# A change to a kernel

A Trainium2 kernel in raw Bass. Each change is traced through the code before it is run; then its result is given, and at the end why.

## The inputs

From the reference program:

~~~python
D_MODEL = 1024
BATCH = 1
SEQ = 1024
DEPTH = 2
CHUNK = 64
Q_BLOCK = 128
EPS = 1e-6
A_HEADS = D_MODEL // 128
A_HEAD_DIM = 64
A_V_DIM = 2 * A_HEAD_DIM
B_HEAD_DIM = 64
B_Q_HEADS = D_MODEL // B_HEAD_DIM
B_KV_HEADS = 4
B_GROUP = B_Q_HEADS // B_KV_HEADS
WINDOW = 128
WINDOW_CHUNKS = WINDOW // CHUNK
D_FF = 4 * D_MODEL
N_A = (DEPTH + 1) // 2
N_B = DEPTH - N_A
kernel_name = "yoco_diffattn_swa_sink_alibi_trunk"
_drawn_inputs = setup_inputs
def setup_inputs(seed: int = 0) -> dict:
    key = jax.random.key(seed)
    ks = jax.random.split(key, 24)
    f32 = jnp.float32
    res_scale = (2.0 * DEPTH) ** -0.5
    def nrm(k, shape, scale):
        return jax.random.normal(k, shape, f32) * scale
    def gain(k, shape):
        return 1.0 + 0.05 * jax.random.normal(k, shape, f32)
    a_qkv_out = 2 * A_HEADS * 2 * A_HEAD_DIM + A_HEADS * A_V_DIM
    return {
        "x": jax.random.normal(ks[0], (BATCH, SEQ, D_MODEL), f32),
        "attn_norm_g": gain(ks[1], (DEPTH, D_MODEL)),
        "mlp_norm_g": gain(ks[2], (DEPTH, D_MODEL)),
        "a_w_qkv": nrm(ks[3], (N_A, D_MODEL, a_qkv_out), D_MODEL ** -0.5),
        "a_q_norm_g": gain(ks[4], (N_A, A_HEAD_DIM)),
        "a_k_norm_g": gain(ks[5], (N_A, A_HEAD_DIM)),
        "a_lambda_q1": nrm(ks[6], (N_A, A_HEAD_DIM), 0.1),
        "a_lambda_k1": nrm(ks[7], (N_A, A_HEAD_DIM), 0.1),
        "a_lambda_q2": nrm(ks[8], (N_A, A_HEAD_DIM), 0.1),
        "a_lambda_k2": nrm(ks[9], (N_A, A_HEAD_DIM), 0.1),
        "a_subln_g": gain(ks[10], (N_A, A_V_DIM)),
        "a_w_o": nrm(ks[11], (N_A, A_HEADS * A_V_DIM, D_MODEL), (A_HEADS * A_V_DIM) ** -0.5 * res_scale),
        "kv_norm_g": gain(ks[12], (D_MODEL,)),
        "w_kv": nrm(ks[13], (D_MODEL, 2 * B_KV_HEADS * B_HEAD_DIM), D_MODEL ** -0.5),
        "kv_k_norm_g": gain(ks[14], (B_HEAD_DIM,)),
        "b_w_q": nrm(ks[15], (N_B, D_MODEL, B_Q_HEADS * B_HEAD_DIM), D_MODEL ** -0.5),
        "b_q_norm_g": gain(ks[16], (N_B, B_HEAD_DIM)),
        "b_sinks": nrm(ks[17], (N_B, B_Q_HEADS), 1.0),
        "b_w_o": nrm(ks[18], (N_B, B_Q_HEADS * B_HEAD_DIM, D_MODEL), (B_Q_HEADS * B_HEAD_DIM) ** -0.5 * res_scale),
        "mlp_w_up": nrm(ks[19], (DEPTH, D_MODEL, D_FF), D_MODEL ** -0.5),
        "mlp_w_down": nrm(ks[20], (DEPTH, D_FF, D_MODEL), D_FF ** -0.5 * res_scale),
    }
def setup_inputs(seed=0):
    import zlib
    import numpy as np
    out = dict(_drawn_inputs(seed))
    spreads = {}
    factors = {'a_q_norm_g': 3.183,
     'a_k_norm_g': 2.784,
     'a_lambda_q1': 5.37,
     'a_lambda_k2': 8.0,
     'kv_norm_g': 7.11,
     'kv_k_norm_g': 8.0,
     'b_q_norm_g': 8.0,
     'b_sinks': 8.0}
    for name, (base, spread) in spreads.items():
        noise = np.random.default_rng([zlib.crc32(name.encode()), seed]).standard_normal(out[name].shape)
        drawn = base * np.exp(spread * noise) if base else spread * noise
        out[name] = __import__('jax').numpy.asarray(drawn.astype(out[name].dtype))
    for name, factor in factors.items():
        out[name] = (out[name] * factor).astype(out[name].dtype)
    return out
~~~

## The kernel

This version passes the check below. Parts that the changes do not touch are left out, as marked.

~~~python
from contextlib import ExitStack
import concourse.bass as bass
import numpy as np
from concourse import mybir
ALU = mybir.AluOpType
ACT = mybir.ActivationFunctionType
F32 = mybir.dt.float32
F32R = mybir.dt.float32r
I32 = mybir.dt.int32
AX_X = mybir.AxisListType.X
P = 128
D = 1024
S = 1024
KC = D // P
NB = S // P
HALF = S // 2
NH = D // P
HD = 64
# ... lines 19 to 22 left out
EPS = 1e-6
LAM0 = 0.8 - 0.6 * float(np.exp(-0.3 * 0))
# ... lines 25 to 34 left out
LOWEST = -3.0e38
EARLY = (7, 3)
O_STEP = 4
CONSTS = 18
# ... lines 39 to 88 left out
def refill_at(k):
    steps = (1, 2, 4, 5, 6, 7, 8, 8, 9, 10, 11, 11, 12, 13)
    return [(s, h) for s in range(SLICES) for h in range(14) if 7 * (NU + 4 * s - 1) + steps[h] == k]
def trunk(nc, io):
    ctx = ExitStack()
    with ctx:
        def sb(name, shape, dt=F32, scope=ctx):
            return scope.enter_context(nc.sbuf_tensor(name, shape, dt))
        def sem(name):
            return ctx.enter_context(nc.semaphore(name))
        ident = sb("ident", [P, P])
        ones = sb("ones", [P, P])
        gains = sb("gains", [P, 5, KC])
        heads64 = sb("heads64", [P, 8])
        gsub = sb("gsub", [P, 1])
        lam_in = sb("lam_in", [HD, 4])
        lam_pr = sb("lam_pr", [HD, 2])
        lam_e = sb("lam_e", [P, 2])
        neg_lam = sb("neg_lam", [P, 1])
        sink_col = sb("sink_col", [16, 1])
        sink_dg = sb("sink_dg", [16, 16])
        sinks = sb("sinks", [P, 16])
        slopes = sb("slopes", [P, NH + 16])
        k_gain = sb("k_gain", [P, NH])
        msq = sb("msq", [P, NB])
        row_r = sb("row_r", [P, NB])
        row_r2 = sb("row_r2", [P, NB])
        chain_v = sb("chain_v", [P, 8])
        chain_s = sb("chain_s", [P, NB * KVH], I32)
        chain_t = sb("chain_t", [P, 2, NB])
# ... lines 119 to 125 left out
        scope_q.close()
        scope = ExitStack()
# ... lines 128 to 133 stand in the diff
        kT_hi = [sb(f"kT_hi{i}", [P, S], F32R, scope) for i in range(2)]
        kT_lo = [sb(f"kT_lo{i}", [P, S], F32R, scope) for i in range(2)]
        qT_hi = sb("qT_hi", [P, S], F32R, scope)
        qT_lo = sb("qT_lo", [P, S], F32R, scope)
        wT_hi = sb("wT_hi", [P, NB, P], F32R, scope)
        wT_lo = sb("wT_lo", [P, NB, P], F32R, scope)
# ... lines 140 to 149 stand in the diff
        pb = [sb(f"pb{i}", [P, GRP, 256], F32, scope) for i in range(2)]
        scope.close()
        xop01 = sb("xop01", [P, 7, 2, 2, HALF], F32R)
        scope = ExitStack()
# ... lines 154 to 156 left out
        scope = ExitStack()
# ... lines 158 to 167 left out
        a_hi = sb("a_hi", [P, KC, S], F32R)
        a_lo = sb("a_lo", [P, KC, S], F32R)
        scope = ExitStack()
# ... lines 171 to 188 left out
        scope = ExitStack()
# ... lines 190 to 210 left out
        pad_b = sb("pad_b", [P, 176], F32, scope)
# ... lines 212 to 217 stand in the diff
        w_quad = [sb(f"w_quad{i}", [P, 2, 4, 256], F32) for i in range(2)]
        w_op = sb("w_op", [P, 7, 2, HALF], F32R)
        w_sum = [sb(f"w_sum{i}", [P, 4, P], F32) for i in range(2)]
        ss = sb("ss", [P, S], F32)
# ... lines 222 to 226 left out
        score = [ctx.enter_context(nc.psum_tensor(f"score{i}", [P, 2 * HALF], F32)) for i in range(2)]
        proj = ctx.enter_context(nc.psum_tensor("proj", [P, HALF], F32))
        trb = [ctx.enter_context(nc.psum_tensor(f"trb{i}", [P, HALF], F32)) for i in range(2)]
        pv = ctx.enter_context(nc.psum_tensor("pv", [P, HALF], F32))
        bank = [[score[i][:, HALF * h:HALF * (h + 1)] for h in range(2)] for i in range(2)]
        x_dram = nc.dram_tensor("xT_dram", [P, KC, S], F32, kind="Internal").ap()
        u_dram = nc.dram_tensor("u_dram", [NU, P, 7, HALF], F32, kind="Internal").ap()
        const_in, made, made2, made3 = sem("const_in"), sem("made"), sem("made2"), sem("made3")
# ... lines 235 to 240 stand in the diff
        wa_hi_done, wa_lo_done, wa_read = sem("wa_hi_done"), sem("wa_lo_done"), sem("wa_read")
        qkv_ready, qkv_free, qkv_copied, sq_done, red_done = (
            sem("qkv_ready"), sem("qkv_free"), sem("qkv_copied"), sem("sq_done"), sem("red_done"))
# ... lines 244 to 280 left out
        def chunk_of(t, c, half):
            cols = slice(HALF * half, HALF * (half + 1))
            if isinstance(c, int):
                return t[:, c, cols]
# ... lines 285 to 292 stand in the diff
                head(2 * i + 2, 0, True, True, True, True)
            head(NH - 3, 1, True, True, True, True)
            head(NH - 2, 0, True, True, True, False)
            if last_head:
                last_head()
            else:
                head(NH - 1, 1, True, True, False, False)
# ... lines 300 to 334 left out
        def rsqrt_guess(dve, out, vec, n):
            v, sh = vec[:, 0:n], chain_s[:, 0:n]
            dve.drain()
            dve.tensor_scalar(sh, v.bitcast(I32), 1, None, ALU.logical_shift_right)
            dve.drain()
            return dve.tensor_scalar(out.bitcast(I32), sh, -1.0, float(0x5F3759DF), ALU.mult, ALU.add)
        def rsqrt_steps(eng, out, vec, t, n):
            v, t, half_v = vec[:, 0:n], t[:, 0, 0:n], t[:, 1, 0:n]
            for i in range(3):
                if i:
                    eng.drain()
                eng.tensor_tensor(t, out, out, ALU.mult)
                if i == 0:
                    eng.tensor_scalar(half_v, v, -0.5, None, ALU.mult)
                eng.drain()
                eng.tensor_tensor(t, t, half_v, ALU.mult)
                eng.drain()
                eng.tensor_scalar(t, t, 1.5, None, ALU.add)
                eng.drain()
                last = eng.tensor_tensor(out, out, t, ALU.mult)
            return last
        def pair_of(s, par):
            if s == 1:
                return par, slice(6 * P, 8 * P)
            return 1 - par, slice((s - 3) * P, (s - 1) * P)
        def proj_bank(n):
            return pv if isinstance(n, int) and n < 2 * NB and n % 2 == 0 else proj
        def wa_rows(part, pair, even):
# ... lines 363 to 369 stand in the diff
            return score[0][:, first + lo:first + 256]
        def uses_b(g, lag, proj_on, which):
            if isinstance(g, int) and g == 0:
# ... lines 373 to 379 left out
        def _(sp):
# ... lines 381 to 388 stand in the diff
            for i, src in enumerate((io["a_q_norm_g"][0], io["a_k_norm_g"][0], io["b_q_norm_g"][0], io["kv_k_norm_g"])):
                for half in range(2):
                    small.append((heads64[HD * half:HD * (half + 1), i:i + 1], src.rearrange("(p a) -> p a", a=1)))
# ... lines 392 to 397 left out
            def load_wa(hq, i):
                for t in range(3):
                    sp.dma_start(wa_raw[i][:, :, t, :],
# ... lines 401 to 410 stand in the diff
            with sp.Fori(1, NH) as hq:
                for i in range(4):
                    sp.wait_ge(wa_lo_done, hq * 4 + (i - 3))
                    load_wa(hq, i)
            w_out = (io["a_w_o"][0], io["b_w_o"][0])
            w_up, w_down = io["mlp_w_up"], io["mlp_w_down"]
            def segment(seg):
# ... lines 418 to 423 left out
                def load_pair(n):
                    if n < NU:
                        src = up[:, :, :, 256 * n:256 * (n + 1)]
                    else:
                        s, p = divmod(n - NU, 4)
                        src = w_down[seg][D * s:D * (s + 1), 256 * p:256 * (p + 1)].rearrange(
                            "(kp j p) n -> p j kp n", j=2, p=P)
                    for j in range(2):
                        sp.dma_start(w_quad[n % 2][:, j, :, :], src[:, j, :, :]).then_inc(wq_in[n % 2], 16)
                def load_unit(u):
                    for i in range(2):
                        for half in range(2):
                            sp.dma_start(quad[u % 2][:, TILE[i, half], :],
                                         x_dram[:, 2 * u + i, HALF * half:HALF * (half + 1)]).then_inc(quad_in[u % 2], 16)
# ... lines 438 to 444 stand in the diff
                load_wo(1)
# ... lines 446 to 599 left out
            def head(h, par, attn, tail, qkv, more):
                for s in range(NB):
                    if s % 2 == 1 and qkv:
                        pool.wait_ge(qk_rstd, h * 4 + 4 + s // 2 + 1)
                        norm_steps(rstd_qk[s // 2 % 2][:, :], chain_q[s // 2 % 2], 8)
                        v = qk2[:, s % 4 - 1:s % 4 + 1, :].rearrange("p a (b d) -> p (a b) d", d=HD)
                        pool.tensor_tensor(v, v, rstd_qk[s // 2 % 2][:, :].unsqueeze(2).to_broadcast([P, 8, HD]), ALU.mult)\
                            .then_inc(qk_normed, 1)
                    if s == 1 and tail:
                        pool.wait_ge(o_rstd, h)
                        norm_steps(rstd_o[:, :], chain_o, NB)
                        o = head_out[1 - par]
                        pool.tensor_tensor(o, o,
                                           rstd_o[:, :].unsqueeze(2).to_broadcast([P, NB, P]), ALU.mult)\
                            .then_inc(o_normed, 1)
# ... lines 615 to 734 left out
        @block.scalar
# ... lines 736 to 750 stand in the diff
                    act.wait_ge(panel_half, panel * 2 - 2)
                copy(w_hi[slot], w_raw[slot]).then_inc(w_hi_done, 1)
            def wa_split(hq, even, first=0, end=4):
                for i in range(first, end):
                    if i == 0 and (not isinstance(hq, int) or hq > 1):
                        act.wait_ge(qkv_ready, (hq - 1) * NB)
                    if isinstance(hq, int) and hq == 1 and i in (1, 2):
                        act.wait_ge(wa_read, i)
                    elif i == max(first, 1) and (not isinstance(hq, int) or hq > 0):
                        act.wait_ge(qkv_ready, hq * NB)
                    act.wait_ge(wa_in[i], hq * 48 + 48)
                    copy(wa_rows(0, i, even).rearrange("p k n -> p (k n)"),
                         wa_raw[i][:, :, :, :].rearrange("p k t n -> p (k t n)")).then_inc(wa_hi_done, 1)
            def exps(h, s, par, i):
# ... lines 765 to 767 left out
                for c, p in ((0, p0[s % 2]), (1, p1s[i])):
                    nc.scalar.activation(p[:, 0:keys], p[:, 0:keys], ACT.Exp, bias=nm_a[i][:, c:c + 1],
                                         scale=one(slopes, h),
                                         accum_out=ssum[par][:, c, s:s + 1]).then_inc(exp_done, 1)
            def high_wT(uses, s):
                for i in range(2):
                    if ("lag", s, i) in uses:
                        b, _, n = uses["lag", s, i]
                        blocks = (s - 1) % NB + 1
                        cols = P * (min(4 * i + 4, blocks) - 4 * i)
                        act.wait_ge(tr_ready, n + 1)
                        copy(wT_hi[:, 4 * i:4 * i + cols // P, :].rearrange("p a n -> p (a n)"),
                             trb[b][:, 0:cols]).then_inc(wT_hi_done, 1)
            def high_pair(uses, h, s, par):
                b, _, n = uses["pair", s]
                kp, cols = pair_of(s, par)
                act.wait_ge(tr_ready, n + 1)
                copy(qT_hi[:, cols], trb[b][:, 0:256])
                copy(kT_hi[kp][:, cols], trb[b][:, 256:512], one(k_gain, h if s == 1 else h + 1)).then_inc(pair_hi, 1)
            def last_head():
# ... lines 788 to 791 left out
                for s in range(NB):
# ... lines 793 to 797 left out
                    if s == 1:
                        act.wait_ge(red_done, NH * NB)
                        square_outputs(h * 4 - 1, 1 - par, 4)
                        act.drain()
# ... lines 802 to 811 left out
            def high_early(c):
                uses = uses_a(c + 1, True, True, c + 1 < NH - 1)
                for i in range(2):
# ... lines 815 to 823 stand in the diff
                        exps(h, s, par, 0)
                    squares = tail if s == 1 else attn and s in (3, 5)
                    if squares:
                        act.wait_ge(red_done, t + NB)
                        if s == 1:
                            square_outputs(h * 4 - 1, 1 - par, 4)
                            act.drain()
                        square_outputs(h * 4 + s // 2, 1 - par if s == 1 else par, (s - 3) % NB)
                    if s == NB - 2 and more and not attn:
                        wa_split(h + 2, par == 0, 1, 3)
                    act.wait_ge(qkv_ready, t + NB + 1)
                    if s == 0 and tail:
                        act.wait_ge(v_first_read, h)
                    rows = qkv_bank(h, s)
                    copy(v_parts[1 - par][:, s, 0, :], rows[:, 256:384], row_r[:, s:s + 1])
                    copy(qk2[:, s % 4, :], rows[:, 0:256]).then_inc(qkv_copied, 1)
                    urgent = attn and s in (5, 7)
                    if urgent:
                        high_pair(uses, h, s, par)
                    if s == NB - 1 and more:
                        wa_split(h + 2, par == 0, 1 if attn else 3, 4)
                    if squares:
                        act.drain()
                    if not isinstance(h, int) or h >= 0 or s:
                        act.wait_ge(red_done, t + NB)
                    act.wait_ge(qkv_copied, t + NB + 1)
# ... lines 850 to 856 stand in the diff
            def evac_o(uses, h):
                for i in range(2):
                    b, _, n = uses["o", i]
                    act.wait_ge(tr_ready, n + 1)
                    copy(chunk_of(oT, h, i), trb[b][:, :], gsub[:, 0:1]).then_inc(tr_free[b], 1)
            def square_outputs(count, par, b):
                act.wait_ge(pv_free, count)
                for i in range(2):
# ... lines 865 to 878 stand in the diff
                copy(wT_hi[:, 4 * i:4 * i + 4, :].rearrange("p a n -> p (a n)"), trb[b][:, :]).then_inc(wT_hi_done, 1)
            square_outputs(NH * 4, 1, NB - 2)
            evac_o(last_uses, NH - 1)
            def wb_split(job, gain):
# ... lines 883 to 885 left out
                for k in range(KC):
                    copy(wb_hi[:, k, :], wb_raw[:, k, :], gains[:, gain, k:k + 1]).then_inc(wb_hi_done, 1)
            def segment(seg):
# ... lines 889 to 892 left out
                def op_of_weights(k):
# ... lines 894 to 904 left out
                    copy(w_part(kind, 0).rearrange("p (k n) -> p k n", n=P), w_full(n, kind)).then_inc(wop_hi, 1)
# ... lines 906 to 956 left out
                def x_bank(n):
                    return score[0][:, HALF * (n % 2):HALF * (n % 2 + 1)]
# ... lines 959 to 990 left out
                def last_hi(n, t):
# ... lines 992 to 994 left out
                    cols = slice(HALF * half, HALF * (half + 1))
# ... lines 996 to 1040 left out
            def raw_and_squares(n, dst, red):
# ... lines 1042 to 1045 left out
                nc.scalar.activation(sq_b[:, :], rows, ACT.Square).then_inc(sqb_done, 1)
                copy(dst, rows).then_inc(pb_free, 1)
            act.wait_ge(ss_sum, 2)
# ... lines 1049 to 1055 stand in the diff
                     row_r[:, s:s + 1]).then_inc(vb_hi_done, 1)
            def project_rows(t, s):
                raw_and_squares(t + 2 * NB, qraw_b[s % 4][:, :], t + NB)
            def steps(g, lag, proj_on, which, more=True):
                uses = uses_b(g, lag, proj_on, which)
                for s in which:
# ... lines 1062 to 1066 left out
                    for b in range(2):
                        if ("p", s, b) in uses:
                            act.wait_ge(bm_ready[b], uses["p", s, b] + 1)
                            copy(wTb_hi[:, b, :], trb[b][:, :]).then_inc(bm_hi[b], 1)
# ... lines 1071 to 1074 left out
                    if (s >= 1 or lag) and (proj_on or s == 0):
# ... lines 1076 to 1080 left out
                        nc.scalar.activation(es_b[par][:, :], esin_b[par][:, :], ACT.Exp).then_inc(expb_done, 1)
                    if s >= 3 or lag:
# ... lines 1083 to 1085 left out
                        dst = oT[:, bass.ds(g_o * 2, 2), P * o_t:P * (o_t + 1)]
                        copy(dst, score[1][:, HALF:HALF + 256].rearrange("p (a n) -> p a n", a=2)).then_inc(ot_free, 1)
# ... lines 1088 to 1105 left out
        def _(dve):
            def low(out, full, hi, scale=None):
                if scale is None:
# ... lines 1109 to 1130 stand in the diff
                rsqrt_guess(dve, row_r[:, :], chain_v, NB)
                dve.drain()
                rsqrt_steps(dve, row_r[:, :], chain_v, chain_t, NB)
                return nc.vector.tensor_scalar(msq[:, :], chain_v[:, 0:NB], EPS, None, ALU.mult)
            def wa_split(hq, even, first=0, end=4):
                for i in range(first, end):
                    dve.wait_ge(wa_hi_done, hq * 4 + i + 1)
# ... lines 1138 to 1170 stand in the diff
                        if s == O_STEP and ("pair", s - 1) in uses:
                            low_pair(uses, h, s - 1, par)
                    for i in range(2):
                        if ("lag", s, i) in uses:
                            low_wT(uses["lag", s, i], i, (s - 1) % NB, wt_use(h, s, i))
                    if attn and s == 0:
                        maxima(h, s, 0)
                    if s % 2 and ("lag", s - 1, 0) in uses:
                        take_outputs(t - 2, 1 - par if s == 1 else par, (s - 3) % NB)
                    if s and attn:
                        row_sums(h, s - 1)
                    elif tail:
                        row_sums(h - 1, NB - 1)
                    if s == 2 and ("pair", 1) in uses and attn:
                        low_pair(uses, h, 1, par)
                    if s == 2 and tail:
                        o_factors(h, 1 - par)
                    if attn:
                        mix(h, s, par, 0)
                    if s == NB - 2 and more and not attn:
                        wa_split(h + 2, par == 0, 1, 3)
                    dve.wait_ge(qkv_copied, t + NB + 1)
                    low(v_parts[1 - par][:, s, 1, :], qkv_bank(h, s)[:, 256:384], v_parts[1 - par][:, s, 0, :],
                        row_r[:, s:s + 1])\
                        .then_inc(qkv_free, 1)
                    if not attn:
# ... lines 1197 to 1204 stand in the diff
                m = stat_m[:, 4 * (s % 2):4 * (s % 2) + 4]
                nc.vector.tensor_reduce(m, sq_a[:, :].rearrange("p (a d) -> p a d", d=HD), AX_X, ALU.add)\
# ... lines 1207 to 1212 left out
                if s % 2:
                    rsqrt_guess(dve, rstd_qk[s // 2 % 2][:, :], chain_q[s // 2 % 2], 8).then_inc(qk_rstd, 1)
            def maxima(h, s, i):
                t, keys = h * NB + s, P * (s + 1)
                for c, p in ((0, p0[s % 2]), (1, p1s[i])):
# ... lines 1218 to 1223 left out
                    nc.vector.tensor_tensor_reduce(
                        out=p[:, 0:keys], in0=score[c][:, 0:keys], in1=dist_a[:, S - keys:S],
                        scale=1.0, scalar=LOWEST, op0=ALU.add, op1=ALU.max,
                        accum_out=mx_a[i][:, c:c + 1]).then_inc(score_max, 1)
# ... lines 1228 to 1230 left out
            def mix(h, s, par, i):
# ... lines 1232 to 1234 left out
                dve.drain()
# ... lines 1236 to 1242 left out
            def low_pair(uses, h, s, par):
                b, _, n = uses["pair", s]
                kp, cols = pair_of(s, par)
# ... lines 1246 to 1249 left out
            def last_head():
# ... lines 1251 to 1269 left out
            def low_wT(use, i, block_s, wt):
                b, _, n = use
                cols = P * (min(4 * i + 4, block_s + 1) - 4 * i)
# ... lines 1273 to 1275 left out
                low(view(wT_lo), trb[b][:, 0:cols], view(wT_hi)).then_inc(tr_free[b], 1)
# ... lines 1277 to 1281 left out
            def o_factors(done, par):
# ... lines 1283 to 1286 left out
                dve.drain()
                nc.vector.scalar_tensor_tensor(out=chain_o[:, :], in0=s0sq[:, :], scalar=EPS,
                                               in1=chain_o[:, :], op0=ALU.mult, op1=ALU.add)
                rsqrt_guess(dve, rstd_o[:, :], chain_o, NB).then_inc(o_rstd, 1)
            def wt_use(h, s, i):
# ... lines 1292 to 1299 stand in the diff
            o_factors(NH, 1)
# ... lines 1301 to 1305 left out
            def segment(seg):
                def add(out, a, b):
# ... lines 1308 to 1315 left out
                def unit_lo(u, slot):
                    dve.wait_ge(op_hi, unit_splits(seg, u, slot))
                    low(x_part(slot, u, 1), quad[u % 2][:, slot, :], x_part(slot, u, 0)).then_inc(op_split, 1)
                def add_x(i):
                    u = i // 2
                    for half in range(2):
# ... lines 1322 to 1326 left out
                        add(xs[:, half, :], bank[i % 2][half], quad[u % 2][:, TILE[i % 2, half], :]).then_inc(xs_ready, 1)
                dve.wait_ge(o_split, seg * KC + EARLY[seg])
                for c in range(EARLY[seg], KC):
                    dve.wait_ge(o_split_hi, seg * (KC - EARLY[0]) + c - EARLY[seg] + 1)
                    low(a_lo[:, c, :], oT[:, c, :], a_hi[:, c, :]).then_inc(o_split, 1)
# ... lines 1332 to 1469 left out
            def steps(g, lag, proj_on, which, more=True):
                uses = uses_b(g, lag, proj_on, which)
                for s in which:
# ... lines 1473 to 1483 left out
                    if prev:
# ... lines 1485 to 1490 left out
                        for j in range(GRP):
                            nc.vector.tensor_tensor_reduce(
                                out=pb[par][:, j, lo:256], in0=score_cols(j, lo),
                                in1=bias_b[:, j, lo:256], scale=1.0, scalar=LOWEST, op0=ALU.add, op1=ALU.max,
                                accum_out=mx_b[:, j:j + 1])
# ... lines 1496 to 1506 left out
                    if (s >= 2 or lag) and (proj_on or s < 2):
# ... lines 1508 to 1510 left out
                        dve.drain()
                        nc.vector.reciprocal(rc_b[:, :], den_b[:, :])
                        dve.drain()
# ... lines 1514 to 1517 left out
                        dve.drain()
# ... lines 1519 to 1521 left out
                    if ("k", 0) in uses and s == 0:
                        for b in range(2):
                            dve.wait_ge(bm_hi[b], uses["k", b] + 1)
                            low(kTb_lo[:, HALF * b:HALF * (b + 1)], trb[b][:, :], kTb_hi[:, HALF * b:HALF * (b + 1)],
                                heads64[:, 5:6]).then_inc(bm_free[b], 1)
# ... lines 1527 to 1537 left out
        def _(pe):
            def mm(out, a, b, start, stop, **kw):
                return nc.tensor.matmul(out, a, b, start=start, stop=stop, **kw)
            def three(out, a, b, start, stop, **kw):
# ... lines 1542 to 1562 stand in the diff
            def transpose_weights(uses, s, block_s, tw):
                pe.wait_ge(mixed, tw + 1)
# ... lines 1565 to 1593 left out
            def scores(h, s, par):
                t = h * NB + s
                if s % 2 == 0:
# ... lines 1597 to 1602 stand in the diff
                    for i, (qT, kT) in enumerate(((qT_hi, kT_hi), (qT_hi, kT_lo), (qT_lo, kT_hi))):
                        for c in range(2):
                            rows = slice(HD * c, HD * (c + 1))
# ... lines 1606 to 1617 left out
            def last_head():
# ... lines 1619 to 1633 left out
            def head(h, par, attn, tail, qkv, more):
                uses = uses_a(h, attn, tail, qkv)
                last_two = None
                for s in range(NB):
# ... lines 1638 to 1641 left out
                    if lag:
                        transpose_weights(uses, s, (s - 1) % NB, t - 1)
# ... lines 1644 to 1653 stand in the diff
                                         tuple(wa_rows(part, k // 2, par == 1)[:, k % 2, :] for part in range(2)),
                                         k == 0, k == KC - 1)
                        two = isinstance(h, int) and h < 0 and s == NB - 2
# ... lines 1657 to 1662 stand in the diff
                                for i in range(3):
# ... lines 1664 to 1667 left out
                                    last_two.then_inc(wa_read, 1)
# ... lines 1669 to 1675 stand in the diff
                    if s == O_STEP and tail:
                        transpose_outputs(uses, h, 1 - par)
# ... lines 1678 to 1914 left out
    arrays, io = {}, {}
# ... lines 1916 to 1918 left out
        io[name] = nc.dram_tensor(f"in_{name}", a.shape, _mybir.dt.from_np(a.dtype), kind="ExternalInput").ap()
# ... lines 1920 to 1923 left out
~~~

## The check

Each version is built for the chip and then run in the instruction-level simulator with its race detector on. The run must end, and the outputs must be finite and agree with the reference within bounds. A version can fail by a data race, a semaphore race, a deadlock, NaN or inf, wrong values, a read of memory that it has not written, or a refusal by the build. The simulator fills memory that was never written with NaN and refuses most reads of bytes that still belong to an earlier tile.

## Change 1, to the kernel above

~~~diff
--- before.py
+++ after.py
@@ -128,6 +128,10 @@
         skip_o = sb("skip_o", [P, 5, S], F32, scope)
         wa_even = sb("wa_even", [P, 2, 2, 3 * P], F32R, scope)
         scope.close()
+        scope = ExitStack()
+        x_tok1 = sb("x_tok1", [P, 4, D], F32, scope)
+        x_stage_end = sb("x_stage3", [P, 2, HALF], F32, scope)
+        scope.close()
         xT = sb("xT", [P, KC, S])
         scope = ExitStack()
         v_parts = [sb(f"v_parts{i}", [P, NB, 2, P], F32R, scope) for i in range(2)]
@@ -140,10 +144,12 @@
         p0 = [sb(f"p0_{i}", [P, S], F32, scope) for i in range(2)]
         scope.close()
         scope = ExitStack()
-        x_tok = sb("x_tok", [P, NB, D], F32, scope)
-        x_stage = [sb(f"x_stage{i}", [P, HALF], F32, scope) for i in range(4)]
-        x_junk = sb("x_junk", [P, D], F32, scope)
+        x_tok = [sb("x_tok0", [P, 4, D], F32, scope)]
+        skip_x = sb("skip_x", [P, 6 * S], F32, scope)
+        x_stage = [sb(f"x_stage{i}", [P, 2, HALF], F32, scope) for i in range(3)]
         scope.close()
+        x_tok.append(x_tok1)
+        x_stage.append(x_stage_end)
         scope = ExitStack()
         b_hi = sb("b_hi", [P, KC, S], F32R, scope)
         vb = sb("vb", [P, NB, KVH, 2, HD], F32R, scope)
@@ -212,6 +218,12 @@
         bias_b = sb("bias_b", [P, GRP, 256], F32, scope)
         scope.close()
         scope = ExitStack()
+        skip_j0 = sb("skip_j0", [P, S], F32, scope)
+        x_junk = [sb("x_junk0", [P, D], F32, scope)]
+        skip_j1 = sb("skip_j1", [P, 10 * S], F32, scope)
+        x_junk.append(sb("x_junk1", [P, D], F32, scope))
+        scope.close()
+        scope = ExitStack()
         skip_a = sb("skip_a", [P, 8 * S], F32, scope)
         p1s = [p1, sb("p1_last", [P, S], F32, scope)]
         scope.close()
@@ -235,6 +247,7 @@
         small_mm, sinks_done, lam_exp = sem("small_mm"), sem("sinks_done"), sem("lam_exp")
         x_half_in = [sem(f"x_half_in{i}") for i in range(2)]
         x_tr, x_hi_done, x_staged, x_bank_free = sem("x_tr"), sem("x_hi_done"), sem("x_staged"), sem("x_bank_free")
+        x_staged_v, x_squared = sem("x_staged_v"), sem("x_squared")
         x_stored = [sem(f"x_stored{i}") for i in range(4)]
         row_stats, gain_in = sem("row_stats"), sem("gain_in")
         wa_in = [sem(f"wa_in{i}") for i in range(4)]
@@ -285,8 +298,11 @@
             return t[:, bass.ds(c, 1), cols].rearrange("p a n -> p (a n)")
         def one(t, c):
             return t[:, c:c + 1] if isinstance(c, int) else t[:, bass.ds(c, 1)]
-        def run_heads(eng, head, last_head=None):
-            head(-1, 1, False, False, True, True)
+        def run_heads(eng, head, last_head=None, first_head=None):
+            if first_head:
+                first_head()
+            else:
+                head(-1, 1, False, False, True, True)
             head(0, 0, True, False, True, True)
             with eng.Fori(0, 2) as i:
                 head(2 * i + 1, 1, True, True, True, True)
@@ -363,7 +379,13 @@
             if even and pair == 0:
                 return wa_even[:, part, :, :]
             return (wa_hi, wa_lo)[part][:, 2 * pair:2 * pair + 2, :]
+        def x_bank(n):
+            if n < KC:
+                return bank[n % 2][n // 2 % 2]
+            return bank[0][n % 2]
         def qkv_bank(h, s):
+            if isinstance(h, int) and h < 0 and s in (2, 3):
+                return bank[1][s - 2]
             return pv if isinstance(h, int) and h < 0 and s % 2 == 0 else proj
         def score_cols(j, lo):
             first = HALF * (j % 2) + 256 * (j // 2)
@@ -381,8 +403,11 @@
             def col(dst, src, done):
                 sp.dma_start(dst, src, allow_slow_non_contiguous=True).then_inc(done, 16)
             col(gains[:, 0, :], io["attn_norm_g"][0].rearrange("(c p) -> p c", p=P), gain_in)
-            for b in range(NB):
-                sp.dma_start(x_tok[:, b, :], io["x"][0, P * b:P * (b + 1), :]).then_inc(x_half_in[b // 4], 16)
+            def load_x(half):
+                for b in range(4):
+                    sp.dma_start(x_tok[half][:, b, :], io["x"][0, P * (4 * half + b):P * (4 * half + b + 1), :])\
+                        .then_inc(x_half_in[half], 16)
+            load_x(0)
             small = [(gains[:, i + 1, :], src.rearrange("(c p) -> p c", p=P))
                      for i, src in enumerate((io["mlp_norm_g"][0], io["mlp_norm_g"][1],
                                               io["kv_norm_g"], io["attn_norm_g"][1]))]
@@ -401,10 +426,13 @@
                                  wqkv[:, 2 * i:2 * i + 2, t, bass.ds(hq * P, P)]).then_inc(wa_in[i], 16)
             for i in range(4):
                 load_wa(0, i)
-            for n in range(2 * KC):
-                sp.wait_ge(x_staged, n + 1)
-                sp.dma_start(x_dram[:, n % KC, HALF * (n // KC):HALF * (n // KC + 1)],
-                             x_stage[n % 4][:, :]).then_inc(x_stored[n % 4], 16)
+            load_x(1)
+            for n in range(0, 2 * KC, 2):
+                sp.wait_ge(x_staged, n // 2 + 1)
+                sp.wait_ge(x_staged_v, n // 2 + 1)
+                sp.dma_start(x_dram[:, n % KC:n % KC + 2, HALF * (n // KC):HALF * (n // KC + 1)],
+                             x_stage[n // 2 % 4][:, :, :]).then_inc(x_stored[n // 2 % 4], 16)
+                col(*small.pop(0), const_in)
                 col(*small.pop(0), const_in)
             for dst, src in small:
                 col(dst, src, const_in)
@@ -438,7 +466,7 @@
                 if seg == 0:
                     sp.wait_ge(qkv_ready, NH * NB)
                     for i in range(4):
-                        sp.wait_ge(x_stored[i], 4 * 16)
+                        sp.wait_ge(x_stored[i], 2 * 16)
                 else:
                     sp.wait_ge(pb_ready, 6 * NB)
                 load_wo(0)
@@ -736,15 +764,52 @@
         def _(act):
             def copy(out, in_, scale=1.0):
                 return nc.scalar.activation(out, in_, ACT.Copy, scale=scale)
-            act.wait_ge(gain_in, 16)
-            for n in range(2 * KC):
-                half, c = divmod(n, KC)
-                act.wait_ge(x_tr, n + 1)
-                ps = bank[n % 2][n // 2 % 2]
-                copy(a_hi[:, c, HALF * half:HALF * (half + 1)], ps, gains[:, 0, c:c + 1]).then_inc(x_hi_done, 1)
-                if n >= 4:
-                    act.wait_ge(x_stored[n % 4], 16 * (n // 4))
-                copy(x_stage[n % 4][:, :], ps).then_inc(x_staged, 1)
+            act.wait_ge(made, 2)
+            copy(x_junk[0][:, 0:1], ones[:, 0:1])
+            act.drain()
+            def x_units(first, end):
+                for n in range(first, end):
+                    half, c = divmod(n, KC)
+                    act.wait_ge(x_tr, n + 1)
+                    copy(a_hi[:, c, HALF * half:HALF * (half + 1)], x_bank(n), gains[:, 0, c:c + 1]).then_inc(x_hi_done, 1)
+                    if n % 2 == 0:
+                        if n >= 8:
+                            act.wait_ge(x_stored[n // 2 % 4], 16)
+                        copy(x_stage[n // 2 % 4][:, 0, :], x_bank(n)).then_inc(x_staged, 1)
+            def x_squares(b):
+                nc.scalar.activation(x_junk[0][:, :], x_tok[b // 4][:, b % 4, :], ACT.Square,
+                                     accum_out=msq[:, b:b + 1]).then_inc(x_squared, 1)
+                act.drain()
+            def first_head():
+                def step(s):
+                    head(-1, 1, False, False, True, True, (s,))
+                act.wait_ge(gain_in, 16)
+                for i, (n0, n1) in enumerate(((0, 3), (3, 5), (5, 7), (7, 8))):
+                    x_units(n0, n1)
+                    wa_split(0, True, i, i + 1)
+                x_squares(0)
+                x_squares(1)
+                x_units(8, 12)
+                act.wait_ge(row_stats, 1)
+                step(0)
+                step(1)
+                x_units(12, 14)
+                x_squares(4)
+                x_squares(5)
+                step(2)
+                x_units(14, 16)
+                act.wait_ge(const_in, 16 * CONSTS)
+                act.wait_ge(sinks_done, 1)
+                step(3)
+                act.wait_ge(row_stats, 2)
+                step(4)
+                step(5)
+                act.wait_ge(small_mm, 1)
+                nc.scalar.activation(lam_e[:, :], score[0][:, 0:2], ACT.Exp).then_inc(lam_exp, 1)
+                step(6)
+                step(7)
+                for i in range(4):
+                    act.wait_ge(x_stored[i], 2 * 16)
             def split_panel(panel, use, slot):
                 act.wait_ge(w_in[slot], use * 16 + 16)
                 if not isinstance(panel, int) or panel >= 2:
@@ -815,9 +880,9 @@
                     b, before, _ = uses["o", i]
                     act.wait_ge(tr_free[b], before + 1)
                 copy(a_hi[:, c, :], oT[:, c, :]).then_inc(o_early_hi, 1)
-            def head(h, par, attn, tail, qkv, more):
+            def head(h, par, attn, tail, qkv, more, steps=range(NB)):
                 uses = uses_a(h, attn, tail, qkv)
-                for s in range(NB):
+                for s in steps:
                     t = h * NB + s
                     high_wT(uses, s)
                     if attn:
@@ -850,7 +915,7 @@
                     nc.scalar.activation(sq_a[:, :], qk2[:, s % 4, :], ACT.Square).then_inc(sq_done, 1)
                     if ("pair", s) in uses and not urgent:
                         high_pair(uses, h, s, par)
-                    if s == 2 and more:
+                    if s == (2 if attn else 4) and more:
                         wa_split(h + 2, par == 0, 0, 1)
                     if s == O_STEP and tail:
                         evac_o(uses, h - 1)
@@ -865,14 +930,7 @@
                     last = nc.scalar.activation(sq_a[:, P * i:P * (i + 1)], head_out[par][:, b + i, :], ACT.Square,
                                                 accum_out=oss[:, b + i:b + i + 1])
                 last.then_inc(o_squared, 1)
-            wa_split(0, True)
-            for i in range(4):
-                act.wait_ge(x_stored[i], 4 * 16)
-            act.wait_ge(small_mm, 1)
-            nc.scalar.activation(lam_e[:, :], proj[:, 0:2], ACT.Exp).then_inc(lam_exp, 1)
-            act.wait_ge(const_in, 16 * CONSTS)
-            act.wait_ge(row_stats, 1)
-            run_heads(act, head, last_head)
+            run_heads(act, head, last_head, first_head)
             for i in range(2):
                 b, _, n = last_uses["lag", 0, i]
                 act.wait_ge(tr_ready, n + 1)
@@ -1049,7 +1107,7 @@
             for s in range(NB):
                 raw_and_squares(s, kraw[:, s, :], s)
             wb_split(1, 3)
-            act.wait_ge(row_stats, 2)
+            act.wait_ge(row_stats, 4)
             for s in range(NB):
                 act.wait_ge(pb_ready, NB + s + 1)
                 copy(vb[:, s, :, 0, :], proj_bank(NB + s)[:, 0:256].rearrange("p (a d) -> p a d", d=HD),
@@ -1109,22 +1167,35 @@
                     return nc.vector.tensor_tensor(out, full, hi.bitcast(F32), ALU.subtract)
                 return nc.vector.scalar_tensor_tensor(out=out, in0=full, scalar=scale, in1=hi.bitcast(F32),
                                                       op0=ALU.mult, op1=ALU.subtract)
-            dve.wait_ge(gain_in, 16)
-            for n in range(2 * KC):
-                half, c = divmod(n, KC)
-                cols = slice(HALF * half, HALF * (half + 1))
-                dve.wait_ge(x_hi_done, n + 1)
-                dve.wait_ge(x_staged, n + 1)
-                low(a_lo[:, c, cols], bank[n % 2][n // 2 % 2], a_hi[:, c, cols], gains[:, 0, c:c + 1])\
-                    .then_inc(x_bank_free, 1)
-                if c % 2 == 0:
-                    b = n // 2
-                    dve.wait_ge(x_half_in[half], 64)
-                    if n:
-                        dve.drain()
-                    nc.vector.tensor_tensor_reduce(out=x_junk[:, :], in0=x_tok[:, b, :], in1=x_tok[:, b, :],
-                                                   scale=1.0, scalar=0.0, op0=ALU.mult, op1=ALU.add,
-                                                   accum_out=msq[:, b:b + 1])
+            def x_units(first, end):
+                for n in range(first, end):
+                    half, c = divmod(n, KC)
+                    cols = slice(HALF * half, HALF * (half + 1))
+                    if n % 2:
+                        dve.wait_ge(x_tr, n + 1)
+                        if n >= 8:
+                            dve.wait_ge(x_stored[n // 2 % 4], 16)
+                        nc.vector.tensor_copy(x_stage[n // 2 % 4][:, 1, :], x_bank(n)).then_inc(x_staged_v, 1)
+                    else:
+                        dve.wait_ge(x_staged, n // 2 + 1)
+                    dve.wait_ge(x_hi_done, n + 1)
+                    low(a_lo[:, c, cols], x_bank(n), a_hi[:, c, cols], gains[:, 0, c:c + 1]).then_inc(x_bank_free, 1)
+            def x_squares(b):
+                dve.drain()
+                nc.vector.tensor_tensor_reduce(out=x_junk[1][:, :], in0=x_tok[b // 4][:, b % 4, :],
+                                               in1=x_tok[b // 4][:, b % 4, :],
+                                               scale=1.0, scalar=0.0, op0=ALU.mult, op1=ALU.add,
+                                               accum_out=msq[:, b:b + 1])
+            def half_factors(half):
+                r, v, m = (t[:, 4 * half:4 * half + 4] for t in (row_r, chain_v, msq))
+                dve.wait_ge(x_squared, 2 * half + 2)
+                dve.drain()
+                nc.vector.tensor_scalar(v, m, 1.0 / D, EPS, ALU.mult, ALU.add)
+                rsqrt_guess(dve, r, v, 4)
+                dve.drain()
+                rsqrt_steps(dve, r, v, chain_t, 4)
+                nc.vector.tensor_scalar(m, v, EPS, None, ALU.mult)
+                dve.drain().then_inc(row_stats, 1)
             def row_factors():
                 dve.drain()
                 nc.vector.tensor_scalar(chain_v[:, 0:NB], msq[:, :], 1.0 / D, EPS, ALU.mult, ALU.add)
@@ -1138,33 +1209,62 @@
                     low(wa_rows(1, i, even).rearrange("p k n -> p (k n)"),
                         wa_raw[i][:, :, :, :].rearrange("p k t n -> p (k t n)"),
                         wa_rows(0, i, even).rearrange("p k n -> p (k n)")).then_inc(wa_lo_done, 1)
-            wa_split(0, True)
-            dve.wait_ge(const_in, 16 * CONSTS)
-            dve.wait_ge(made2, 1)
-            nc.vector.tensor_tensor(lam_pr[:, 0:1], lam_in[:, 0:1], lam_in[:, 1:2], ALU.mult)
-            nc.vector.tensor_tensor(lam_pr[:, 1:2], lam_in[:, 2:3], lam_in[:, 3:4], ALU.mult)
-            nc.vector.tensor_scalar(sink_dg[:, :], ident[0:16, 0:16], sink_col[:, 0:1], None, ALU.mult)
-            for i in range(2):
-                nc.vector.scalar_tensor_tensor(out=heads64[:, 4 + i:5 + i], in0=heads64[:, 2 * i:2 * i + 1],
-                                               scalar=HD ** -0.5, in1=heads64[:, 2 * i + 1:2 * i + 2],
-                                               op0=ALU.mult, op1=ALU.mult)
-            dve.drain()
-            nc.vector.tensor_scalar(k_gain[:, :], k_gain[:, :], heads64[:, 4:5], None, ALU.mult)
-            nc.vector.tensor_scalar(gsub[:, :], gsub[:, :], 1.0 - LAM0, None, ALU.mult).then_inc(sinks_done, 1)
-            row_factors()
-            dve.drain()
-            dve.wait_ge(lam_exp, 1)
-            nc.vector.tensor_copy(sinks[:, :], proj[:, 16:32])
-            nc.vector.tensor_tensor(neg_lam[:, :], lam_e[:, 1:2], lam_e[:, 0:1], ALU.subtract)
-            dve.drain()
-            nc.vector.tensor_scalar(neg_lam[:, :], neg_lam[:, :], -LAM0, None, ALU.add)
-            dve.drain().then_inc(row_stats, 1)
+            def constants():
+                dve.wait_ge(const_in, 16 * CONSTS)
+                dve.wait_ge(made2, 1)
+                nc.vector.tensor_tensor(lam_pr[:, 0:1], lam_in[:, 0:1], lam_in[:, 1:2], ALU.mult)
+                nc.vector.tensor_tensor(lam_pr[:, 1:2], lam_in[:, 2:3], lam_in[:, 3:4], ALU.mult)
+                nc.vector.tensor_scalar(sink_dg[:, :], ident[0:16, 0:16], sink_col[:, 0:1], None, ALU.mult)
+                for i in range(2):
+                    nc.vector.scalar_tensor_tensor(out=heads64[:, 4 + i:5 + i], in0=heads64[:, 2 * i:2 * i + 1],
+                                                   scalar=HD ** -0.5, in1=heads64[:, 2 * i + 1:2 * i + 2],
+                                                   op0=ALU.mult, op1=ALU.mult)
+                dve.drain()
+                nc.vector.tensor_scalar(k_gain[:, :], k_gain[:, :], heads64[:, 4:5], None, ALU.mult)
+                nc.vector.tensor_scalar(gsub[:, :], gsub[:, :], 1.0 - LAM0, None, ALU.mult).then_inc(sinks_done, 1)
+            def lambdas():
+                dve.wait_ge(lam_exp, 1)
+                nc.vector.tensor_copy(sinks[:, :], score[0][:, 16:32])
+                nc.vector.tensor_tensor(neg_lam[:, :], lam_e[:, 1:2], lam_e[:, 0:1], ALU.subtract)
+                dve.drain()
+                nc.vector.tensor_scalar(neg_lam[:, :], neg_lam[:, :], -LAM0, None, ALU.add)
+                dve.drain().then_inc(row_stats, 1)
+            def first_head():
+                def step(s):
+                    head(-1, 1, False, False, True, True, (s,))
+                dve.wait_ge(gain_in, 16)
+                for i, (n0, n1) in enumerate(((0, 3), (3, 5), (5, 7), (7, 8))):
+                    x_units(n0, n1)
+                    wa_split(0, True, i, i + 1)
+                x_squares(2)
+                x_squares(3)
+                half_factors(0)
+                x_units(8, 12)
+                step(0)
+                step(1)
+                x_units(12, 14)
+                dve.wait_ge(x_half_in[1], 64)
+                x_squares(6)
+                x_squares(7)
+                constants()
+                step(2)
+                x_units(14, 16)
+                step(3)
+                half_factors(1)
+                step(4)
+                step(5)
+                lambdas()
+                step(6)
+                step(7)
+                for i in range(4):
+                    dve.wait_ge(x_stored[i], 2 * 16)
+                dve.wait_ge(made3, 1)
             def split_panel(panel, use, slot):
                 dve.wait_ge(w_hi_done, panel + 1)
                 low(w_lo[slot], w_raw[slot], w_hi[slot]).then_inc(w_lo_done, 1)
-            def head(h, par, attn, tail, qkv, more):
+            def head(h, par, attn, tail, qkv, more, steps=range(NB)):
                 uses = uses_a(h, attn, tail, qkv)
-                for s in range(NB):
+                for s in steps:
                     t = h * NB + s
                     if attn and s:
                         maxima(h, s, 0)
@@ -1197,8 +1297,8 @@
                         row_sums(h, s)
                     if ("pair", s) in uses and (s in (5, 7) or not attn):
                         low_pair(uses, h, s, par)
-                    if s in (2, NB - 1) and more:
-                        wa_split(h + 2, par == 0, *((0, 1) if s == 2 else (1 if attn else 3, 4)))
+                    if s in (2 if attn else 4, NB - 1) and more:
+                        wa_split(h + 2, par == 0, *((0, 1) if s < NB - 1 else (1 if attn else 3, 4)))
             def row_sums(h, s):
                 t, hq = h * NB + s, h + 1
                 dve.wait_ge(sq_done, t + NB + 1)
@@ -1292,8 +1392,7 @@
                 block_s = (s - 1) % NB
                 before = sum(lag_banks(x) for x in range(block_s))
                 return (h - 1 if s == 0 else h) * 12 + before + i
-            dve.wait_ge(made3, 1)
-            run_heads(dve, head, last_head)
+            run_heads(dve, head, last_head, first_head)
             for i in range(2):
                 low_wT(last_uses["lag", 0, i], i, NB - 1, wt_use(NH, 0, i))
             take_outputs(NH * NB - 1, 1, NB - 2)
@@ -1542,21 +1641,23 @@
                 mm(out, a[0], b[0], start, False, **kw)
                 mm(out, a[0], b[1], False, False, **kw)
                 return mm(out, a[1], b[0], False, stop, **kw)
-            pe.wait_ge(made2, 1)
-            for n in range(2 * KC):
+            def transpose_x(n):
                 half, c = divmod(n, KC)
                 if c == 0:
                     pe.wait_ge(x_half_in[half], 64)
                 if n >= 4:
-                    pe.wait_ge(x_bank_free, n - 3)
+                    pe.wait_ge(x_bank_free, n - 3 if n < KC else n - 1)
                 for b in range(4):
-                    last = nc.tensor.transpose(bank[n % 2][n // 2 % 2][:, P * b:P * (b + 1)],
-                                               x_tok[:, 4 * half + b, P * c:P * (c + 1)], ident[:, :])
+                    last = nc.tensor.transpose(x_bank(n)[:, P * b:P * (b + 1)],
+                                               x_tok[half][:, b, P * c:P * (c + 1)], ident[:, :])
                 last.then_inc(x_tr, 1)
+            pe.wait_ge(made2, 1)
+            for n in range(KC):
+                transpose_x(n)
             def small_products():
                 pe.wait_ge(sinks_done, 1)
-                mm(proj[:, 0:2], ones[0:HD, :], lam_pr[:, :], True, True)
-                mm(proj[:, 16:32], ones[0:16, :], sink_dg[:, :], True, True).then_inc(small_mm, 1)
+                mm(score[0][:, 0:2], ones[0:HD, :], lam_pr[:, :], True, True)
+                mm(score[0][:, 16:32], ones[0:16, :], sink_dg[:, :], True, True).then_inc(small_mm, 1)
             def bank_for(b, before):
                 if not isinstance(before, int) or before > 0:
                     pe.wait_ge(tr_free[b], before)
@@ -1597,6 +1698,8 @@
                     pe.wait_ge(kT_done, h * 4 + s // 2 + 1)
                 if not isinstance(h, int) or h or s:
                     pe.wait_ge(score_max, t * 2)
+                else:
+                    pe.wait_ge(row_stats, 3)
                 q = slice(P * s, P * (s + 1))
                 for k0 in range(0, P * (s + 1), HALF):
                     k1 = min(k0 + HALF, P * (s + 1))
@@ -1644,10 +1747,8 @@
                     if qkv:
                         if not isinstance(h, int) or h >= 0:
                             pe.wait_ge(qkv_free, t + NB)
-                        elif s >= 2:
-                            pe.wait_ge(qkv_free, s - 1)
-                        elif s == 1:
-                            pe.wait_ge(row_stats, 1)
+                        elif s >= 4:
+                            pe.wait_ge(qkv_free, s - 3 if s < 6 else s - 1)
                         def chunk(k, s):
                             tok = slice(P * s, P * (s + 1))
                             return three(qkv_bank(h, s)[:, 0:384], (a_hi[:, k, tok], a_lo[:, k, tok]),
@@ -1657,6 +1758,8 @@
                         for k in range(KC if not isinstance(h, int) or h >= 0 or s < NB - 1 else 0):
                             if s == 0 and k % 2 == 0:
                                 pe.wait_ge(wa_lo_done, h * 4 + 4 + k // 2 + 1)
+                            if isinstance(h, int) and h < 0 and s in (0, 4):
+                                pe.wait_ge(x_bank_free, 2 * s + k + 1)
                             last = chunk(k, s)
                             if two and k == 3:
                                 pe.wait_ge(qkv_free, NB - 2)
@@ -1669,7 +1772,10 @@
                         if isinstance(h, int) and h < 0 and s == NB - 1:
                             last = last_two
                         last.then_inc(qkv_ready, 1)
-                        if isinstance(h, int) and h < 0 and s == 0:
+                        if isinstance(h, int) and h < 0 and s < 4:
+                            transpose_x(KC + 2 * s)
+                            transpose_x(KC + 2 * s + 1)
+                        if isinstance(h, int) and h < 0 and s == 5:
                             small_products()
                     if ("pair", s) in uses:
                         transpose_pair(uses, h, s)
~~~

### Trace

1. The hunks in order.
 - SBUF: `x_tok1` (16 KiB) and `x_stage3` (4 KiB) lie under the later `xT`. `x_tok0`, a 24 KiB skip and three 4 KiB stages lie over `v_parts`..`p0`. Two `x_junk` buffers lie under `w_quad`..`ss`.
 - Semaphores: `x_staged_v` and `x_squared` are new. `row_stats` now counts to 4, and `x_stored` ends at 32.
 - `run_heads` takes `first_head`. `x_bank` is new. `qkv_bank(-1, 2/3)` becomes `bank[1][0/1]`.
 - SP: `load_x(1)` follows the `wa` loads. There are eight paired stores with two `small.pop(0)` each.
 - ACT and DVE: x units, squares, factors, constants and the steps of head -1 are interleaved.
 - PE: transposes 8..15 sit between steps 0..3. `small_products` moves to `score[0]` after step 5. The `qkv_free` waits are changed, and the `x_bank_free` waits of steps 0 and 4 are new.

2. SBUF overlays. `x_tok1` plus `x_stage3` is 16384 + 4096 = 20480 bytes, exactly `skip_o` (5*1024*4), so `wa_even` is not touched. After `v_parts` (16 KiB), `kT_hi`, `kT_lo`, `qT_hi`, `qT_lo` reach 40 KiB, `wT_hi` 40..44, `wT_lo` 44..48, `p0` 48..56. `x_tok0` takes 0..16 and `skip_x` ends at 40, so the stages take 40..52. Does head -1 write `v_parts[0]` (0..8 KiB) over blocks 0 and 1 while they are read? ACT squares those two blocks itself and drains before `step(0)`. PE's transposes 0..7 precede `qkv_ready` 1, and the DVE `low` waits for `qkv_copied`. Blocks 2 and 3 lie under `v_parts[1]`, written in head 0. The stages meet `wT` and `p0` only after both engines wait `x_stored[i]` at 32. This closes. Other tenants of the `skip_o` area stand in left-out lines.

3. Junk buffers. `x_junk0` is at 4..8 KiB of its scope, and `x_junk1` is at 4+4+40 = 48 KiB, where `ss` later lies (16+28+4 = 48). The top at 52 KiB is no higher than `ss` already reaches. Each ACT write is followed by a drain, and each DVE write is preceded by one.

4. PSUM banks of the transposes. n=4 used `bank[0][0]`; n=8 reuses it and waits `x_bank_free` 7, needing 5. n=9 takes `bank[0][1]`, last used by n=6, and waits 8, needing 7. n=10 waits 9, which is unit 8 freed. n=15 waits 14, which is unit 13 freed. Steps 2 and 3 write `bank[1][0]` and `bank[1][1]`, last used by n=5 and n=7. Step 0 has waited `x_bank_free` up to 8. For qkv, s=4 waits 1, s=5 waits 2 and s=6 waits 5, each the earlier user of pv or proj. Step 4 waits `x_bank_free` 9..16, so `small_products` finds `bank[0][0]` free. Head 0 waits `row_stats` 3 before it writes `score[0]`. This closes.

5. Do ACT and DVE read one bank at once? For odd n, ACT runs `copy(a_hi..., x_bank(n), ...)` after `x_tr` n+1. DVE runs `tensor_copy(x_stage...[:, 1, :], x_bank(n))` after the same `x_tr` n+1 and before its `x_hi_done` wait. For n=1 both read `bank[1][0]` with nothing between them. The Trainium skill's PSUM page says two engines reading one bank and quadrant together also raise a collision. On the chip this is a real hazard. For the check it is a possible finding, since no bytes are written and whether the detector counts two reads is not settled by the code.

6. Staging counts. Pair m uses slot m%4. ACT and DVE fill one half each and from n=8 wait `x_stored` 16. The second store of a slot needs both halves staged, so it cannot add to the semaphore before both of those waits are met. `x_squared` reaches 2 and then 4, matching `2 * half + 2`. `row_stats` goes 1, 2, 3, and 4 at the later `row_factors`, which matches the new wait.

7. Progress through the first half. PE transposes 0..7 wait for frees 1..4, which DVE gives in units 0..3. ACT and DVE interleave the four `wa` splits in the same order. PE step 0 needs `wa_lo_done` 4 and `x_bank_free` 8, both reached. ACT does squares 0 and 1, so `half_factors(0)` passes. Units 8..11 need transposes 8..11, which come after PE steps 0 and 1. Their frees come from DVE `x_units(8, 12)`. `row_stats` 1 is already given, and steps 0 and 1 run on both engines. DVE units 12 and 13 then follow.

8. DVE next runs `constants()`, whose first line is `dve.wait_ge(const_in, 16 * CONSTS)`, with `CONSTS = 18`, so 288. Only afterwards come `step(2)` and `x_units(14, 16)`. Can SP deliver 288 by then? SP runs `for n in range(0, 2 * KC, 2)`: wait `x_staged` n//2+1, wait `x_staged_v` n//2+1, store, then two pops. The trip n=0 waits 1 and 1 and issues constants 1 and 2. The trip n=6 waits 4 and 4 and issues 7 and 8. The trip n=12 waits 7 and 7 (units 12 and 13) and issues 13 and 14. The trip n=14 waits 8 and 8, so it needs ACT's stage of unit 14 and DVE's stage of unit 15.

9. DVE's unit 15 increment is `.then_inc(x_staged_v, 1)` inside `x_units(14, 16)`, behind `constants()`. Before that trip SP has issued 14 constants, giving 224. The two pops of n=14, and the rest in `for dst, src in small`, lie behind the wait.

10. Could other constants fill the gap? The printed list has 4 gains and 8 `heads64` columns; lines 392 to 397 are left out. The loop pops 16, so if all constants number 18, at most two are issued outside those pops. Even if both came early, the semaphore would reach 16*16 = 256, below 288. The two constants of the last trip are indispensable. Only a total of 20 or more would rescue the wait, and `CONSTS` counts 18.

11. The cycle is: DVE waits `const_in` 288; SP waits `x_staged_v` 8 before issuing the last constants; that increment is DVE's own, later in its queue. ACT does not break it. It can reach at most its `step(2)`, whose following work needs DVE, and it never increments `x_staged_v`. In the passing code the DVE wait stood after all sixteen x units, so the pacing was harmless. Moving the wait ahead of units 14 and 15 makes the cycle.

12. Remaining places. `small_products` waits `sinks_done`, also in `constants()`, and the `lambdas` chain is otherwise ordered. The `wa_split` move to s=4 for head -1 is made alike on ACT and DVE. These do not matter once the queue stops.

13. Weighing. The concurrent reads of step 5 come earlier in time but count only if the detector treats two reads as a conflict. The cycle of step 11 is present on every schedule and needs only the printed count of 18. The forecast is a deadlock, with DVE in `constants()` and SP on the eighth stage pair.

Verdict before the run: it deadlocks (chance of passing: 5 in 100).

### Result

The version failed with a data race.

~~~text
PsumBankConflict: PSUM bank conflict (core 0): DVE READ(score1) and the earlier Activation READ(score1) both use PSUM bank 2, partitions 0-31, and nothing orders them: the earlier instruction is Activation instruction #4 and engine DVE is only synchronized with Activation instructions through #3.
Prior Instruction I-3322 : ACT Activation wait:S[x_tr]>=2 out=[dt.float32r@a_hi_set+1024:[[8192, 128], [1, 512]]] in=[dt.float32@score1_set:[[1024, 128], [1, 512]], 0, dt.float32@gains_set+1:[[40, 128], [1, 1]], 0] func=ActivationFunctionType.Copy  update:S[x_hi_done]++1
Current Instruction I-8016 : DVE TensorCopy wait:S[x_tr]>=2 out=[dt.float32@x_stage0_set+512:[[1024, 128], [1, 512]]] in=[dt.float32@score1_set:[[1024, 128], [1, 512]]]  update:S[x_staged_v]++1
  Fil
~~~

## Trying a fix

Step 5 found it: I-3322 (ACT copy, `x_hi_done`) and I-8016 (DVE stage, `x_staged_v`) read `score1` at n=1, both after only `x_tr` 2. DVE's read must follow `x_hi_done` n+1. The cycle of steps 8 to 11 also needs `constants()` after unit 15.

~~~diff
--- before.py
+++ after.py
@@ -1173,5 +1173,5 @@
                     cols = slice(HALF * half, HALF * (half + 1))
                     if n % 2:
-                        dve.wait_ge(x_tr, n + 1)
+                        dve.wait_ge(x_hi_done, n + 1)
                         if n >= 8:
                             dve.wait_ge(x_stored[n // 2 % 4], 16)
@@ -1247,7 +1247,7 @@
                 x_squares(6)
                 x_squares(7)
-                constants()
                 step(2)
                 x_units(14, 16)
+                constants()
                 step(3)
                 half_factors(1)
~~~

`x_hi_done` n+1 follows ACT's only read of an odd unit and, through ACT's own `x_tr` wait, the transposes. Even units already wait for `x_staged`. Unit 15 now lets SP issue the last constants before DVE waits for 288, and `sinks_done` still comes before ACT's step 3. The risk is a second conflict under the new overlays or in left-out Pool code; the printed counts close, so a pass is more likely than not. Chance of passing: 77 in 100.

The patched version passed the check.

The run confirms the patched version in the simulator; it was not run on a chip. The first hunk cures the conflict and gives up the overlap of the two reads of an odd bank. The second is not proven, as no run tested it alone, and makes `constants()` later. The try says that the cycle "also needs `constants()` after unit 15", which is too strong: issuing the constants earlier in SP's loop would be another place to mend.

## Why change 1 failed

Two engines may not access one bank and 32-partition quadrant unordered, reads included. The Trainium skill's PSUM page measured ScalarE reads against VectorE reads raising the collision, with wrong data, so a chip would be harmed too where the two reads overlap. The old kernel had DVE wait for both `x_hi_done` and `x_staged` at n+1 before any read of the bank.

The trace in hindsight. Step 5 found the exact pair and n=1, then set it aside: "no bytes are written and whether the detector counts two reads is not settled by the code". Step 13 repeated this and ranked the cycle first. The PSUM page answers the doubt for the chip: it includes reads against reads and reports that pairing on one bank and quadrant as an error on every execute. The checker reports such conflicts as well, and the pair is met at unit 1, long before `constants()`.

The cycle in steps 8 to 11 is a likely second fault, not run on its own, since the patched version mends both. That the constants number 18 and are issued in these places rests partly on left-out lines. One remark in step 11 is false: ACT is not held at `step(2)`. Its `x_units(14, 16)` needs only `x_tr` 15 and 16 and `x_stored[3]` at 16, and PE's transposes 14 and 15 wait for at most `x_bank_free` 14, which DVE has given before `constants()`. ACT therefore runs on to its own wait for `const_in`, which leaves the cycle as it was, because ACT never increments `x_staged_v`. The recounts of bytes and semaphore values in steps 2, 3, 4 and 6 hold.

To carry over. When a change splits PSUM evacuation between ScalarE and VectorE, check that the two engines' accesses to each bank and quadrant, reads against reads included, are ordered by a wait, since a shared producer semaphore orders neither against the other. Rank such a pair by how early it is met.
